# A change to a kernel

A Trainium2 kernel in raw Bass. Each change is traced through the code before it is run; then its result is given, and at the end why.

## The inputs

From the reference program:

~~~python
D_MODEL = 1024
BATCH = 1
SEQ = 512
DEPTH = 2
N_MIXERS = 2
N_A_LAYERS = (DEPTH + 1) // 2
N_B_LAYERS = DEPTH // 2
GDN_HEADS = 8
GDN_DK = 128
GDN_DV = 128
GDN_CONV = 4
GDN_CHUNK = 64
GDN_HK = GDN_HEADS * GDN_DK
GDN_HV = GDN_HEADS * GDN_DV
GDN_IN = 2 * GDN_HK + 2 * GDN_HV + 2 * GDN_HEADS
GDN_CONV_CH = 2 * GDN_HK + GDN_HV
DSW_GROUPS = ((128, 1), (512, 4), (2048, 16))
DSW_N_GROUPS = len(DSW_GROUPS)
DSW_HEADS = 8
DSW_DH = 64
DSW_HG = DSW_HEADS * DSW_DH
DSW_IN = 3 * DSW_N_GROUPS * DSW_HG
REL_BUCKETS = 32
REL_MAX_DIST = 2048
REL_HEADS = DSW_N_GROUPS * DSW_HEADS
FFN_HIDDEN = -(-8 * D_MODEL // (3 * 256)) * 256
RMS_EPS = 1e-6
HEAD_DIM = 64
ROPE_THETA = 10000.0
NORM_EPS = 1e-6
NEG = -1e30
BRANCH_W = D_MODEL // 2
N_BRANCH = 4
NSA_HEADS = BRANCH_W // HEAD_DIM
NSA_KV = 2
NSA_R = NSA_HEADS // NSA_KV
CMP_LEN = 32
CMP_STRIDE = 16
CMP_HIDDEN = 256
SEL_LEN = 64
SEL_TOPK = 16
NSA_WINDOW = 512
SEL_Q_CHUNK = 32
FORCE_BONUS = 1e3
SWA_KV = 2
Q_BLOCK = 128
def setup_inputs(seed=0):
    out = dict(first_inputs(seed))
    for name, value in second_inputs(seed + 1).items():
        if name != "x":
            out[name + "_2"] = value
    return out
def setup_inputs(seed=0):
    import zlib
    import numpy as np
    out = dict(_drawn_inputs(seed))
    spreads = {}
    factors = {'norm_mix': 2.973,
     'gdn_out_norm': 4.472,
     'dsw_q_norm': 27.738,
     'dsw_k_norm': 21.986,
     'swa_sinks_2': 200.0,
     'conv_b_2': 200.0,
     'conv_ln_b_2': 200.0,
     'ffn_conv_b_2': 69.671,
     'norm_ffn': 6.61,
     'rel_bias': 3.225,
     'norm_mix_pre_2': 4.893,
     'norm_mix_post_2': 28.946,
     'norm_ffn_pre_2': 13.969,
     'norm_ffn_post_2': 28.574,
     'nsa_cmp_pos_2': 60.165,
     'conv_ln_g_2': 64.0,
     'pool_scale_2': 11.294,
     'nsa_cmp_w1_2': 2.726}
    for name, (base, spread) in spreads.items():
        noise = np.random.default_rng([zlib.crc32(name.encode()), seed]).standard_normal(out[name].shape)
        drawn = base * np.exp(spread * noise) if base else spread * noise
        out[name] = jnp.asarray(drawn.astype(out[name].dtype))
    for name, factor in factors.items():
        out[name] = (out[name] * factor).astype(out[name].dtype)
    return out
~~~

## The kernel

This version passes the check below. Parts that the changes do not touch are left out, as marked.

~~~python
import math
from contextlib import ExitStack, contextmanager
import numpy as np
import concourse.bass as bass
from concourse import mybir
from concourse.alu_op_type import AluOpType as ALU
F32 = mybir.dt.float32
ACT = mybir.ActivationFunctionType
LOG_AND_EXP, GELU, SILU = 6, 11, 18
NEG_TOP = -3.0e38
AX = mybir.AxisListType
ds = bass.ds
P = 128
S = 512
D = 1024
KT = D // P
TT = S // P
EPS = 1e-6
# ... lines 19 to 24 stand in the diff
LEVELS = 7
WG, WH, WD = 3, 8, 64
# ... lines 27 to 31 left out
FT = F1 // P
BW = 512
IN2 = 3608
CMP_LEN, CMP_STRIDE, CMP_HID = 32, 16, 256
# ... lines 36 to 39 left out
BANK = 58
# ... lines 41 to 46 left out
def constant_tables():
    p = np.arange(P)
    row, col = p[:, None], p[None, :]
# ... lines 50 to 61 left out
    hot = []
# ... lines 63 to 71 left out
    for dil in (4, 16):
        per, i = P // (dil // 4), p % (P // (dil // 4))
        order += [(((dil * i + b * dil // 4 + p // per) % P)[:, None] == col) * 1.0 for b in range(4)]
        of_tile.append(((dil * i) // P)[:, None] == np.arange(4)[None, :])
    t["order"] = np.concatenate(order + of_tile, 1) * 1.0
    inv = (1.0 / (np.float32(10000.0) ** (np.arange(0, 64, 2, dtype=np.float32) / np.float32(64)))).astype(np.float32)
# ... lines 78 to 83 stand in the diff
    seen = [end[None, :] <= (i * P + row) for i in range(TT)]
    t["cmpadd"] = np.concatenate([np.where(m, 0.0, NEG) for m in seen], 1)
    t["cmpmul"] = np.concatenate(seen, 1) * 1.0
    t["poolinv"] = np.broadcast_to(
        np.concatenate([1.0 / np.minimum(np.arange(16) + 1, w) for w in POOLW]), (P, 64))
    return {k: np.ascontiguousarray(v, dtype=np.float32) for k, v in t.items()}
# ... lines 90 to 106 left out
class Core:
    def __init__(self, nc, ctx, ins, out):
# ... lines 109 to 116 left out
        sb = lambda name, shape: ctx.enter_context(nc.sbuf_tensor(name, shape, F32))
        self.banks = [[ctx.enter_context(nc.semaphore(f"bank{b}_{i}")) for i in range(BANK)] for b in range(2)]
# ... lines 119 to 126 left out
        self.ident = sb("ident", [P, P])
        self.ones = sb("ones", [P, P])
# ... lines 129 to 133 left out
        self.ps = ctx.enter_context(nc.psum_tensor("psum", [P, 8, 512], F32))
# ... lines 135 to 137 left out
    def const(self, name, rows=P):
        w = TABLES[name].shape[1]
        return self.ins["constants"][0:rows, PLACES[name]:PLACES[name] + w]
# ... lines 141 to 143 left out
    def stage(self, **buffers):
        self.turn ^= 1
        bank, used = self.banks[self.turn], self.banks[1 - self.turn]
        numbers = [s.num for s in used]
        assert numbers == list(range(numbers[0], numbers[0] + BANK))
        with ExitStack() as ctx:
            made = [ctx.enter_context(self.nc.sbuf_tensor(f"{k}_{self.nc.next_id()}", list(v), F32))
                    for k, v in buffers.items()]
            block = ctx.enter_context(self.nc.Block(no_gpsimd_drain=True))
            @block.gpsimd
            def _(pool):
                pool.sem_clear(range(numbers[0], numbers[-1] + 1))
            yield (block, list(bank), *made)
def stream_weights(sp, c, steps, loads, loaded, done, first=0, ahead=0):
# ... lines 158 to 182 left out
def set_up(c, ring, w_ab, resets, scalars):
    nc, ins = c.nc, c.ins
    rows = []
# ... lines 186 to 198 left out
    for layer in range(DEPTH):
        pos = ins["nsa_cmp_pos_2"]
        vectors(f"cmp_pos{layer}", (pos[layer, 0, :, :], pos[layer, 1, :, :]))
    loads, at = [], 0
# ... lines 203 to 206 left out
        for part, c0, w in parts:
# ... lines 208 to 219 left out
    with c.stage(x_rows=[P, TT, D]) as (block, sems, x_rows):
# ... lines 221 to 224 left out
        row, cond_rows = x_rows[:, 0, 0:512], c.slots[0][0:KT, 2 * D:2 * D + P]
# ... lines 226 to 322 left out
    def __init__(self, c, sems, rows=5, columns=7):
        self.c, self.rows, self.columns = c, rows, columns
# ... lines 325 to 366 left out
    def __init__(self, c, sems, diagonal, gain, shift=None, bank=0):
        self.c, self.diagonal, self.gain, self.shift, self.bank = c, diagonal, gain, shift, bank
# ... lines 369 to 393 left out
class RowStats:
    LAST = KT - 2
    def __init__(self, c, sems, square, total, bank):
        self.c, self.square, self.total, self.bank = c, square, total, bank
# ... lines 398 to 409 left out
        for j, part in enumerate(self.parts(pe)):
# ... lines 411 to 420 left out
    def root(self, act):
# ... lines 422 to 425 left out
        c.nc.scalar.activation(of, of, ACT.Exp, scale=-0.5).then_inc(self.rooted, 1)
# ... lines 427 to 439 left out
        self.loaded, self.done, self.freed, self.before = loaded, done, freed, before
# ... lines 441 to 444 left out
    def sync(self, sp, ahead=0):
# ... lines 446 to 467 left out
def project_out(c, layer, w, kt, moving, finish):
    with c.stage(square=[P, 2, S], total=[P, S]) as (block, sems, square, total):
        out = ProjectOut(c, lambda n: columns(w, n * P, P), kt, moving, sems[0:2], sems[2], sems[3])
        stats = RowStats(c, sems[4:8], square, total, FFN_BANK)
# ... lines 472 to 508 left out
        self.c, self.hidden, self.sums_in, self.sums_hidden, self.work = c, hidden, sums_in, sums_hidden, work
        self.loaded = sems[0:2]
        self.before = 0
# ... lines 512 to 515 left out
        at = {"b11": 0, "b21": 0, "b22": 1, "t3": 1}
# ... lines 517 to 524 left out
    def sync(self, sp, load_in, load_out, ahead=False):
# ... lines 526 to 574 left out
        c, nc, at = self.c, self.c.nc, slice(q * self.HALF, (q + 1) * self.HALF)
# ... lines 576 to 620 left out
        def products(s, bank, hidden, k0, kc, begin, end, folds, first=False):
# ... lines 622 to 742 left out
class LayerAhead:
    HALVES = 2 * ADA_FIRST
    def __init__(self, c, ctx, layer, tile, scratch):
        sb = lambda name, shape: ctx.enter_context(c.nc.sbuf_tensor(name, shape, F32))
        self.c, self.layer, self.scratch = c, layer, scratch
# ... lines 748 to 750 left out
        self.rows = sb("bias_rows_here", [WH, 4, 256])
    def take(self, sems, room):
        self.hot = room.rearrange("p j k n -> p (j k n)")[0:BUCKETS + 1, 0:1024].rearrange("p (g n) -> p g n", g=4)
# ... lines 754 to 786 left out
    def scale_rows(self, dve, q, u, part):
# ... lines 788 to 791 left out
        for at in (2 * part, 2 * part + 1):
            k = 4 * u + at
            row, col = self.tile[:, u, at:at + 1, :], c.cond[:, k:k + 1]
# ... lines 795 to 812 left out
        at, b = 4 * ADA_TILES * self.layer, c.column("b_ada") + 4 * ADA_TILES * self.layer
# ... lines 814 to 817 left out
def swiglu(c, layer, ahead=None):
    nc = c.nc
    w_in, w_out = c.ins["w_ffn_in"][layer, :, :], c.ins["w_ffn_out"][layer, :, :]
    with c.nc.sbuf_tensor(f"ffn_hidden{layer}", [P, FT, S], F32) as hidden:
        with c.stage(gate=[P, 2, S], up=[P, 2, S], total=[P, S], square=[P, 2, S], sums_in=[P, 3, KT // 2, S // 2],
# ... lines 823 to 829 left out
            stats = RowStats(c, sems[16:20], square, total, NORM_BANK)
# ... lines 831 to 863 left out
            def _(act):
                def gates(i, first=0):
# ... lines 866 to 948 left out
    with c.stage(x_rows=[P, TT, D]) as (block, sems, x_rows):
# ... lines 950 to 969 left out
def gdn_rows(c, layer, decay_rows, decay_cols, ring, w_ab, resets, scalars):
    nc = c.nc
    G, E, B = range(3)
    with c.stage(stacked=[P, S], work=[GH, 4, S], root=[P, S]) as (block, sems, stacked, work, root):
# ... lines 974 to 977 left out
        N, REST = len(ring), ADA_ROWS
        row = ring[1][:, 0, :]
# ... lines 980 to 992 left out
        def _(pe):
# ... lines 994 to 1003 left out
            pe.wait_ge(rows_stacked, 4)
# ... lines 1005 to 1014 left out
        def _(act):
# ... lines 1016 to 1018 left out
            link.do(nc.scalar.activation(scalars[:, 2:3], scalars[:, 0:1], ACT.Exp))
            nc.scalar.activation(scalars[:, 3:4], scalars[:, 2:3], ACT.Copy, scale=-1.0).then_inc(rate_ready, 1)
            act.wait_ge(sum_ready, 1)
            link.do(nc.scalar.activation(work[:, 1, :], work[:, 0, :], ACT.Abs))
# ... lines 1023 to 1039 stand in the diff
            norm.vector(dve)
            dve.wait_ge(c.rows_loaded, 96)
            dve.wait_ge(projected, 1)
            nc.vector.tensor_scalar(work[:, 0, :], c.ps[0:GH, 0, :], scalars[:, 1:2], None, ALU.add).then_inc(sum_ready, 1)
            dve.wait_ge(log_ready, 1)
# ... lines 1045 to 1059 stand in the diff
            ada.keep(dve, REST, row)
            ada.add_bias(dve, ADA_FIRST, REST)
# ... lines 1062 to 1068 left out
class HeadProducts(SevenProducts):
# ... lines 1070 to 1074 left out
        self.work = c.x[:, 6:8, :].rearrange("p a s -> p (a s)").rearrange("p (j n) -> p j n", j=4)
# ... lines 1076 to 1082 left out
        nc, b, at = self.c.nc, lambda j: self.block(self.c.slots[pair], j), n * 8 + 4 * pair
# ... lines 1084 to 1098 left out
    def multiply(self, pe, n, pair, which, first=False):
        c, nc, at = self.c, self.c.nc, n * 8 + 4 * pair
# ... lines 1101 to 1130 left out
        nc, p, at, step = self.c.nc, self.product, n * 8 + 4 * pair, n * 2 + pair
# ... lines 1132 to 1142 left out
    def combine_late(self, dve, n, pair, c1, c2):
        nc, p, at, step = self.c.nc, self.product, n * 8 + 4 * pair, n * 2 + pair
        u2, u3, u4 = (self.work[:, j, :] for j in range(3))
        far = slice(self.HALF, S)
# ... lines 1147 to 1149 left out
        dve.wait_ge(self.link, at + 4)
        self.put(c1, far, u4, p(self.P3))
# ... lines 1152 to 1158 stand in the diff
        kb = root[:, 1, :]
        (consts, freed, filtered, convolved, silued, squared, summed, rooted, normed,
         picked, spread, kb_ready, exponent, decayed, products, k_turned, v_turned, q_decayed, dve_link,
# ... lines 1162 to 1165 left out
        raw = [st[name][:, GH - 1, :] for name in ("qk", "lt", "kd")]
        def z(n):
# ... lines 1168 to 1174 stand in the diff
        def _(pool):
            seven.gpsimd(pool)
        @block.tensor
        def _(pe):
            def head(n, s, follow):
# ... lines 1180 to 1187 left out
                for t in range(2):
                    last = nc.tensor.matmul(c.ps[:, 4 + t, :], c.ones[:, :], square[:, t, :], start=True, stop=True)
                last.then_inc(summed, 1)
                if follow:
# ... lines 1192 to 1201 stand in the diff
                    seven.multiply(pe, n + 1, 1, (P1, P2))
                pe.wait_ge(normed, n * 2 + 2)
                for t in range(TT):
                    last = nc.tensor.transpose(c.ps[:, 5, t * P:(t + 1) * P], qkv[:, 1, t * P:(t + 1) * P], c.ident[:, :])
# ... lines 1206 to 1230 left out
            keep_busy(c, pe, 3, 2)
# ... lines 1232 to 1238 stand in the diff
                act.wait_ge(seven.combined, n * 8 + (8 if t == 2 else 4))
                nc.scalar.activation(two_qkv[:, s, t, :], raw[t], ACT.Copy,
                                     scale=c.vec[:, ds(n + (cw + 3 * 24 + t * GH), 1)]).then_inc(filtered, 1)
            def silu(n, s, t):
                act.wait_ge(convolved, n * 3 + (t + 1))
                nc.scalar.activation(two_qkv[:, s, t, :], two_qkv[:, s, t, :], ACT.Silu).then_inc(silued, 1)
# ... lines 1245 to 1251 stand in the diff
                filter_tile(n, s, 2)
                nc.scalar.activation(z(n), z(n), ACT.Silu)
            def head(n, s, follow):
                qkv = two_qkv[:, s, :, :]
# ... lines 1256 to 1262 left out
                for t in range(2):
                    nc.scalar.activation(root[:, t, :], c.ps[:, 4 + t, :], ACT.Ln, bias=c.eps[:, :]).then_inc(rooted, 1)
                for t in range(2):
                    act.wait_ge(rooted, n * 2 + t + 1)
                    nc.scalar.activation(root[:, t, :], root[:, t, :], ACT.Exp, scale=-0.5).then_inc(inverted, 1)
                act.wait_ge(spread, n + 1)
                nc.scalar.activation(st["qd"][:, ds(n, 1), :], c.ps[:, 6, :].unsqueeze(1), ACT.Exp).then_inc(grown_ready, 1)
                act.wait_ge(grown_ready, n + 1)
                nc.scalar.activation(st["ends"][:, ds(n, 1), :], st["qd"][:, ds(n, 1), GC - 1:S:GC], ACT.Copy).then_inc(ends_ready, 1)
                act.wait_ge(exponent, n + 1)
                nc.scalar.activation(decay, decay, ACT.Exp).then_inc(decayed, 1)
# ... lines 1274 to 1281 left out
        @block.vector
# ... lines 1283 to 1289 stand in the diff
                link = Links(dve, taps_link, base + tiles[0] * (GCONV - 2) if tiles[0] else base)
                for t in tiles:
                    dve.wait_ge(filtered, n * 3 + t + 1)
                    for back in range(1, GCONV):
                        ins = nc.vector.scalar_tensor_tensor(
# ... lines 1295 to 1356 left out
def gdn_core(c, layer, st, tt, uu):
# ... lines 1358 to 1360 left out
    with c.stage(levels=[P, LEVELS, P], masked=[P, 2, S], pairs=[P, 2, S], inner=[P, 2, S], scaled=[P, ADA_LATE, S],
                 stats=[P, 3, GH]) as (block, sems, levels, masked, pairs, inner, scaled, stats):
# ... lines 1363 to 1366 left out
        consts, t_begun = sems[28:30]
# ... lines 1368 to 1613 left out
        def _(dve):
# ... lines 1615 to 1626 left out
            def scale_row(i, k):
                half, at = k // (KT // 2), k % (KT // 2)
                to, row, col = scaled[:, ds(i, 1), :], tile[:, half, at:at + 1, :], c.cond[:, k:k + 1]
# ... lines 1630 to 1669 left out
            def normalise(n, f):
# ... lines 1671 to 1681 left out
                nc.vector.tensor_tensor(normed[:, f, :].rearrange("p (h d) -> p h d", d=P),
                                        c.ps[:, 2 + f, :].rearrange("p (h d) -> p h d", d=P),
                                        stats[:, 2, hs].unsqueeze(2).to_broadcast([P, HALF, P]), ALU.mult).then_inc(norm_ready, 1)
# ... lines 1685 to 1701 left out
def gated_deltanet(c, layer):
    nc = c.nc
    with ExitStack() as ctx:
        sb = lambda name, shape: ctx.enter_context(nc.sbuf_tensor(name, shape, F32))
        st = {"z": sb("silu_z", [P, GH, S]), "qd": sb("q_decayed", [P, GH, S]), "qk": sb("qk_decayed", [P, GH, S]),
              "lt": sb("l_transposed", [P, GH, S]), "kbg": sb("keys_beta_decay", [P, GH, S]),
# ... lines 1708 to 1714 stand in the diff
                gdn_rows(c, layer, rows, cols, ring, w_ab, resets, scalars)
            gdn_heads(c, st, rows, cols)
# ... lines 1717 to 1727 left out
class WindowProducts(SevenProducts):
    S1, S2, S3, S4 = 6, 7, 2, 0
    PLACE = {0: (1, 0), 1: (1, 1), 2: (0, 0), 3: (0, 1), 4: (1, 0), 6: (1, 1), 7: (0, 0)}
    def __init__(self, c, sems, h_of, work, raw):
        self.c, self.h_of, self.work, self.raw = c, h_of, work, raw
# ... lines 1733 to 1740 left out
        at = 4 * max(g - 1, 0)
# ... lines 1742 to 1748 left out
        nc, b, at = self.c.nc, lambda j: self.block(self.c.slots[m % 2], j), 4 * (m - 1)
# ... lines 1750 to 1754 left out
        nc, b, at = self.c.nc, lambda j: self.block(self.c.slots[m % 2], j), 4 * (m - 1)
# ... lines 1756 to 1758 left out
    def product(self, r):
        bank, half = self.PLACE[r]
# ... lines 1761 to 1767 left out
        c, nc, at, g = self.c, self.c.nc, 4 * (m - 1), m // (WH // 2)
# ... lines 1769 to 1790 left out
        nc, p, at = self.c.nc, self.product, 4 * (m - 1)
# ... lines 1792 to 1801 left out
        nc, p, at = self.c.nc, self.product, 4 * (m - 1)
# ... lines 1803 to 1812 left out
    for part in (1, 0, 2):
# ... lines 1814 to 1817 left out
def window_attention(c, layer, scratch, biases, o_groups, neg_max, sums, tile):
# ... lines 1819 to 1821 left out
    with c.stage(square=[P, 2, S], root=[P, 2, 8], key_root=[P, S], q_two=[P, 2, S], k_two=[P, 2, S], v_rows=[P, 2, TT, P],
                 probs=[P, 2, 2, 2 * P], probs_t=[P, 2, 4, P], gain=[P, 1], h_four=[P, KT, S],
# ... lines 1824 to 2110 left out
        def _(dve):
# ... lines 2112 to 2137 left out
            def scale_part(r):
# ... lines 2139 to 2145 left out
                for k in range(2 * b, 2 * b + 2):
                    col, row = c.cond[:, k:k + 1], tile[:, half, k % (KT // 2), :]
# ... lines 2148 to 2193 left out
    with c.stage(order=[P, WO + 8], mine=[P, 2, TT, 2, WH, TT], weights=[P, WG, TT, WH], top=[P, TT, WH], total=[P, TT, WH],
                 wide=[P, 2, WG, TT, 2, 64], part=[P, 3, S]) as (block, sems, order, mine, weights, top, total, wide, part):
        (consts, masked, ordered, dve_link, differed, exped, weighed, widened, spread, scaled, added, pool_added, next_cleared, x_back) = sems[:14]
# ... lines 2197 to 2291 left out
def dilated_attention(c, layer, ahead, scratch):
    nc = c.nc
    with ExitStack() as ctx:
        sb = lambda name, shape: ctx.enter_context(nc.sbuf_tensor(name, shape, F32))
        o_groups, o = sb("o_groups", [P, WG * 4, S]), sb("o_windows", [P, 4, S])
        neg_max, sums = sb("neg_max", [P, WG * 32]), sb("sums", [P, WG * 32])
        with nc.sbuf_tensor("biases", [P, WH, 4, P], F32) as biases:
# ... lines 2299 to 2301 left out
def layer_columns(w, layer, n0, n):
    return w.rearrange("l (k p) n -> p l k n", p=P)[:, ds(layer, 1), :, ds(n0, n)].rearrange("p l k n -> p (l k) n")
def layer_gain(c, name, layer):
    at = c.column(name)
    return lambda k: c.vec[:, ds(layer * KT + (at + k), 1)]
Q_A, KV_A, GATE_A, Q_D, KV_D, IN_B, IN_C = 0, 512, 1280, 1304, 1816, 2072, 3096
# ... lines 2308 to 2310 left out
QA0, QA1, KS, KW, VSW, KD, VD, QD0, QD1 = range(9)
# ... lines 2312 to 2316 left out
PLACE = {KD: 0, VD: 1, VSW: 2}
# ... lines 2318 to 2331 left out
    sems = c.next_sems()
# ... lines 2333 to 2342 left out
        self.c, self.sums_in, self.work, self.raw = c, sums_in, work, raw
# ... lines 2344 to 2356 left out
        nc, b, at = self.c.nc, lambda j: self.block(self.c.slots[slot], j), 4 * q
# ... lines 2358 to 2362 left out
        nc, b, at = self.c.nc, lambda j: self.block(self.c.slots[slot], j), 4 * q
# ... lines 2364 to 2374 left out
        c, nc, at = self.c, self.c.nc, 4 * q
# ... lines 2376 to 2395 left out
        nc, p, at = self.c.nc, self.product, 4 * q
# ... lines 2397 to 2412 left out
def attend(c, layer, gates, w1, o_nsa, o_swa, sums_in):
    nc, w_in = c.nc, c.ins["w_in_2"]
# ... lines 2415 to 2424 left out
    RING = 3
# ... lines 2426 to 2434 left out
    def gated_share(share, g, tiles):
        (br, pr, qt), n = tiles[0], len(tiles)
        at = br * 8 + g * 4
        if br == CMP:
            return share, gates[:, 0:n, at + 2 * pr:at + 2 * pr + 2].rearrange("p t a -> p a t")
        if n == 4:
            pairs = gates[:, qt, 8:24].rearrange("p (b x) -> p b x", b=2)[:, :, g * 4:g * 4 + 4].rearrange("p b (r a) -> p a b r", a=2)
            return share.rearrange("p a (b r) -> p a b r", b=2), pairs
        return share, gates[:, qt, at + 2 * pr:at + 2 * pr + 2 * n].rearrange("p (r a) -> p a r", a=2)
    with c.stage(w2=[P, 2, 2, 64], rope=[P, 2, S], band=[P, 2 * P], causal=[P, S],
                 cmpadd=[P, TT * NCMP], cmpmul=[P, TT * NCMP], sinks=[P, DEPTH * 8], minus_sinks=[P, DEPTH * 8],
# ... lines 2446 to 2470 stand in the diff
        @block.sync
        def _(sp):
# ... lines 2473 to 2475 left out
            def swap_halves(g, j):
                for i, t in enumerate(ROPED):
# ... lines 2478 to 2486 left out
                    sp.wait_ge(copied, g * NT + (t + 1))
# ... lines 2488 to 2494 stand in the diff
                    sp.dma_start(w1[half][64 * kv:64 * kv + 64, :, :],
                                 c.ins["nsa_cmp_w1_2"].rearrange("a v (l d) n -> d a v l n", d=64)
                                 [:, ds(layer, 1), kv, half * (CMP_LEN // 2):(half + 1) * (CMP_LEN // 2), :]
                                 .rearrange("d a l n -> d (a l) n")).then_inc(compress_loaded, 16)
# ... lines 2499 to 2504 left out
                    swap_halves(g, j)
# ... lines 2506 to 2517 stand in the diff
            for g in range(GROUPS):
# ... lines 2519 to 2526 left out
                for i, t in enumerate(ROPED):
# ... lines 2528 to 2537 left out
                    nc.gpsimd.tensor_tensor(cross[:, n % 2, :], raw[:, t, :], rope[:, 0, :], ALU.mult).then_inc(turned_with_cos, 1)
# ... lines 2539 to 2541 left out
        def _(pe):
# ... lines 2543 to 2546 left out
            def project(g, j, tiles=None):
                if tiles is None or tiles[0] == STEPS[j][0]:
                    pe.wait_ge(loaded[j % 2], g * ROUND[j % 2] + (FIRST[j % 2] if j < 2 else ROUND[j % 2]))
                if j == 2:
                    pe.wait_ge(gates_ready, 1)
# ... lines 2552 to 2565 left out
            def turn_values(g):
                for i, t in enumerate((VSW, VD)):
                    pe.wait_ge(copied, g * NT + (t + 1))
                    for tt in range(TT):
                        last = nc.tensor.transpose(c.ps[:, 4 + i, tt * P:(tt + 1) * P], raw[:, t, tt * P:(tt + 1) * P], c.ident[:, :])
                    last.then_inc(v_turned, 1)
# ... lines 2572 to 2588 stand in the diff
                        for kv in range(2):
                            r = slice(64 * kv, 64 * kv + 64)
# ... lines 2591 to 2612 left out
            pe.wait_ge(kc_loaded, 64)
# ... lines 2614 to 2620 left out
            turn_gates()
            compress()
# ... lines 2623 to 2629 stand in the diff
                    project(g, 2, (KD, VD))
                else:
# ... lines 2632 to 2708 left out
        def _(act):
            def const(dst, src):
                act.dma_start(dst, src).then_inc(consts, 16)
            const(rope[:, 0, :], c.const("cos"))
            const(rope[:, 1, :], c.const("sin"))
# ... lines 2714 to 2719 stand in the diff
                      c.ins["nsa_cmp_w2_2"].rearrange("a v (f p) n -> p a v f n", p=P)[:, ds(layer, 1), kv, :, :]
                      .rearrange("p a f n -> p (a f) n"))
            act.sem_inc(turned_copied, RING)
            act.sem_inc(o_copied, 1)
            act.wait_ge(consts, CONSTS)
            nc.scalar.activation(minus_sinks[:, :], sinks[:, :], ACT.Copy, scale=-1.0).then_inc(sink_negated, 1)
            for g in range(GROUPS):
# ... lines 2727 to 2733 stand in the diff
                for t in STEPS[j]:
                    if t in (KS, KD):
                        act.wait_ge(seven.combined, 4 * (2 * g + (t == KD) + 1))
                    if t in (KS, KW, KD, VD):
                        at = 4 * g + (KS, KW, KD, VD).index(t)
                        nc.scalar.activation(relay[:, at:at + 1], c.eps[:, :], ACT.Copy).then_inc(copied, 1)
                        continue
# ... lines 2741 to 2746 stand in the diff
            copy_projected(0, 1)
            act.wait_ge(hid_turned, 1)
            nc.scalar.activation(hidden_t[:, :, :, :].rearrange("p a b n -> p (a b n)"), c.ps[:, 2, 0:4 * GROUPS * NCMP],
                                 ACT.Gelu_apprx_tanh).then_inc(hid_back, 1)
            load_table(nc, act, LOG_AND_EXP)
            for g in range(GROUPS):
                for j in range(2 if g == 0 else 0, 3):
                    copy_projected(g, j)
                def copy_sums(o):
                    for pr in range(2):
                        nc.scalar.activation(o[:, ds(g * 2 + pr, 1), :], c.ps[:, 6 + pr, :], ACT.Copy).then_inc(o_copied, 1)
                for t in range(NR + 2):
                    if t >= 2:
                        u = t - 2
                        w, tiles = rounds[u]
                        rows, n, at = min(w, P), len(tiles) * key_tiles(w), 2 * (u % RING)
                        act.wait_ge(turned, g * NR + (u + 1 + RING))
                        act.wait_ge(attended, g * NR + (u + 1))
                        nc.scalar.activation(probs_t[0:rows, u % 2, :, 0:n, :],
                                             c.ps[0:rows, at:at + 2, 0:n * P].rearrange("p a (j n) -> p a j n", j=n),
                                             ACT.Copy).then_inc(turned_copied, 1)
# ... lines 2768 to 2770 left out
                    if t < NR:
# ... lines 2772 to 2774 left out
                        for a in range(2):
                            for i in range(len(tiles)):
                                st = stats[:, :, t % RING, a, i:i + 1]
                                last = nc.scalar.activation(probs[:, t % RING, a, i * w:(i + 1) * w],
                                                            c.ps[:, 2 * (t % RING) + a, i * w:(i + 1) * w], ACT.Exp,
                                                            scale=(-1.0 if negated(t) else 1.0), bias=st[:, 0, :], accum_out=st[:, 1, :])
                        last.then_inc(exped, 1)
                        if t >= NSA_ROUNDS:
                            rest = stats[:, 3, t % RING, :, 0:2]
                            nc.scalar.activation(rest, rest, ACT.Exp).then_inc(sink_ready, 1)
                    if t == 0:
                        for i in range(2):
                            act.wait_ge(v_turned, g * 2 + (i + 1))
                            nc.scalar.activation(v_rows[:, i, :, :], c.ps[:, 4 + i, :].rearrange("p (t n) -> p t n", t=TT),
                                                 ACT.Copy).then_inc(v_ready, 1)
# ... lines 2790 to 2794 left out
        def _(dve):
# ... lines 2796 to 2798 left out
            dve.wait_ge(consts, CONSTS)
            dve.wait_ge(sink_negated, 1)
            dve.wait_ge(kc_copied, GROUPS)
            line = raw[:, 0, :]
            strided = bass.AP(tensor=line.tensor, offset=line.offset,
                              ap=[list(line.ap[0]), [1, CMP_LEN], [S, GROUPS], [CMP_STRIDE, NCMP]])
# ... lines 2805 to 2812 stand in the diff
            dve.wait_ge(cmp_done, 1)
            nc.vector.tensor_copy(k_all[:, :], c.ps[:, 2, 0:GROUPS * NCMP])
            nc.vector.tensor_copy(v_all[:, :, :].rearrange("p g n -> p (g n)"), c.ps[0:NCMP, 2, P:2 * P]).then_inc(all_ready, 1)
            dve.wait_ge(all_ready, 1)
            for g in range(GROUPS):
                dve.wait_ge(o_copied, g * 4 + 1)
                nc.vector.tensor_copy(k_cmp[:, :], k_all[:, ds(g * NCMP, NCMP)])
                nc.vector.tensor_copy(v_cmp[:, :], v_all[:, ds(g, 1), :].rearrange("p a n -> p (a n)")).then_inc(cmp_ready, 1)
# ... lines 2821 to 2837 left out
                dve.wait_ge(causal_ready, 2)
                for t in range(NR + 1):
# ... lines 2840 to 2873 left out
                    if t >= 1:
# ... lines 2875 to 2885 left out
                        if br != SWA and n > 1:
# ... lines 2887 to 2890 left out
                            ins = nc.vector.tensor_tensor(p, p, st[:, 2, :, :].unsqueeze(3).to_broadcast([P, 2, n, w]), ALU.mult)
# ... lines 2892 to 2900 left out
                        if br == CMP:
# ... lines 2902 to 2904 left out
                            ins = nc.vector.tensor_tensor(p, p, cmpmul[:, 0:NCMP].unsqueeze(1).to_broadcast([P, 2, NCMP]), ALU.mult)
                        ins.then_inc(weighed, 1)
class SevenSteps(SevenProducts):
    def __init__(self, c, sems, loaded, done, sums_in, work):
        self.c, self.loaded, self.done, self.sums_in, self.work = c, loaded, done, sums_in, work
# ... lines 2910 to 2917 left out
    def operand(self, name, k):
        N = KT // 2
# ... lines 2920 to 2978 left out
def conv_pool_gates(c, layer, o_conv, o_pool, gates, sums_in):
    nc, w_in, w_gate = c.nc, c.ins["w_in_2"], c.ins["w_gate_2"]
    CT = BW // P
    PAD, PPAD = CONVW - 1, POOLW[-1] - 1
    GLU, POOL, SEVEN, STEPS = CT, CT // 2, 20, 22
    FIRST_GATE = GLU + POOL
    with c.stage(padded=[P, CT, PAD + S], windows=[P, 2, PPAD + S], poolinv=[P, 64],
                 sig=[P, 2, S], w_mix=[P, CT, P], work=[P, 3, S // 2]) as (
            block, sems, padded, windows, poolinv, sig, w_mix, work):
        square, root = padded, sig[:, 0, :]
# ... lines 2989 to 3086 left out
        def _(act):
# ... lines 3088 to 3101 left out
            def copy_mix(t):
                act.wait_ge(mixed, t + 1)
                nc.scalar.activation(o_pool[:, t, :], c.ps[:, 6 + t % 2, :], ACT.Copy,
                                     scale=c.vec[:, ds(layer * CT + (c.column("pool_scale_2") + t), 1)]).then_inc(mix_copied, 1)
# ... lines 3106 to 3169 left out
class AddNormed:
# ... lines 3171 to 3174 left out
    def __init__(self, c, sems, out, gain, square, total, diagonal, next_norm=True):
# ... lines 3176 to 3267 left out
    def finish_vector(self, dve):
# ... lines 3269 to 3272 left out
        def scale(k):
# ... lines 3274 to 3395 left out
    N, BANK, POOL = KT // 2 - 1, 5, 4
# ... lines 3397 to 3413 left out
        nc.scalar.activation(self.z(n), y, ACT.Copy, scale=self.post(n)).then_inc(self.late_kept, 1)
# ... lines 3415 to 3441 left out
    at = (2 * D if n < KT // 2 else 0) + n % 2 * D
# ... lines 3443 to 3448 left out
    with c.stage(square=[P, 2, 3, HS], total=[P, 3, HS], diagonal=[P, 2, HS]) as (block, sems, square, total, diagonal):
# ... lines 3450 to 3643 left out
        with c.stage(raw=[P, 2, 2, S], u=[P, 2, 2, S], square=[P, 2, 3, S], total=[P, 3, S], root=[P, S],
                     sums_hidden=[P, 3, FT // 2, S // 2], work=[P, 3, S // 2]) as (
                block, sems, raw, u, square, total, root, sums_hidden, work):
# ... lines 3647 to 3731 left out
    for layer in range(DEPTH):
# ... lines 3733 to 3771 left out
~~~

## The check

Each version is built for the chip and then run in the instruction-level simulator with its race detector on. The run must end, and the outputs must be finite and agree with the reference within bounds. A version can fail by a data race, a semaphore race, a deadlock, NaN or inf, wrong values, a read of memory that it has not written, or a refusal by the build. The simulator fills memory that was never written with NaN and refuses most reads of bytes that still belong to an earlier tile.

## Change 1, to the kernel above

~~~diff
--- before.py
+++ after.py
@@ -19,6 +19,7 @@
 NEG = -1e30
 DEPTH = 2
 GH, GDK, GCONV, GC = 8, 128, 4, 128
+BETA_ROWS = slice(32, 40)
 GHK = GH * GDK
 GCH = 3 * GHK
 NCH = S // GC
@@ -78,6 +79,7 @@
     ang = np.arange(S, dtype=np.float32)[None, :] * inv[p % 32][:, None]
     t["cos"] = np.cos(ang)
     t["sin"] = np.sin(ang) * np.where(p % 64 < 32, -1.0, 1.0)[:, None]
+    t["gatefold"] = (row % 32 == np.arange(24)[None, :]) * 1.0
     t["swap"] = ((row // 64 == col // 64) & ((row - col) % 64 == 32)) * 1.0
     t["band"] = np.concatenate([np.where(col > row, 0.0, NEG), np.where(col <= row, 0.0, NEG)], 1)
     end = np.arange(NCMP) * CMP_STRIDE + CMP_LEN - 1
@@ -1023,17 +1025,18 @@
             link.do(nc.scalar.activation(work[:, 1, :], work[:, 1, :], ACT.Exp, scale=-1.0))
             nc.scalar.activation(work[:, 1, :], work[:, 1, :], ACT.Ln, bias=1.0).then_inc(log_ready, 1)
             act.wait_ge(scanned, 1)
-            nc.scalar.activation(decay_rows[:, E, :], decay_rows[:, G, :], ACT.Exp).then_inc(e_ready, 1)
+            nc.scalar.activation(decay_rows[0:GH, E, :], decay_rows[0:GH, G, :], ACT.Exp).then_inc(e_ready, 1)
             act.wait_ge(rest_ready, 1)
             act.wait_ge(cleared, 1)
             nc.scalar.activation(stacked[96:96 + GH, :], work[:, 3, :], ACT.Exp).then_inc(rows_stacked, 1)
             act.wait_ge(projected, 1)
-            nc.scalar.activation(decay_rows[:, B, :], c.ps[64:64 + GH, 1, :], ACT.Sigmoid).then_inc(beta_ready, 1)
+            nc.scalar.activation(decay_rows[0:GH, B, :], c.ps[64:64 + GH, 1, :], ACT.Sigmoid).then_inc(beta_ready, 1)
             act.wait_ge(beta_ready, 1)
-            nc.scalar.activation(stacked[32:32 + GH, :], decay_rows[:, B, :], ACT.Copy).then_inc(rows_stacked, 1)
+            nc.scalar.activation(stacked[32:32 + GH, :], decay_rows[0:GH, B, :], ACT.Copy).then_inc(rows_stacked, 1)
+            nc.scalar.activation(decay_rows[BETA_ROWS, B, :], decay_rows[0:GH, B, :], ACT.Copy)
             act.wait_ge(be_ready, 1)
             nc.scalar.activation(stacked[64:64 + GH, :], work[:, 2, :], ACT.Copy).then_inc(rows_stacked, 1)
-            nc.scalar.activation(stacked[0:GH, :], decay_rows[:, G, :], ACT.Copy).then_inc(rows_stacked, 1)
+            nc.scalar.activation(stacked[0:GH, :], decay_rows[0:GH, G, :], ACT.Copy).then_inc(rows_stacked, 1)
         @block.vector
         def _(dve):
             link = Links(dve, dve_link)
@@ -1045,15 +1048,15 @@
             link.do(nc.vector.scalar_tensor_tensor(work[:, 0, :], work[:, 0, :], 0.0, work[:, 1, :], ALU.max, ALU.add))
             dve.wait_ge(rate_ready, 1)
             link.do(nc.vector.tensor_scalar(work[:, 0, :], work[:, 0, :], scalars[:, 3:4], None, ALU.mult))
-            nc.vector.tensor_tensor_scan(decay_rows[:, G, :], resets[:, :], work[:, 0, :], 0.0,
+            nc.vector.tensor_tensor_scan(decay_rows[0:GH, G, :], resets[:, :], work[:, 0, :], 0.0,
                                          ALU.mult, ALU.add).then_inc(scanned, 1)
             dve.wait_ge(scanned, 1)
-            g = decay_rows[:, G, :].rearrange("h (n t) -> h n t", t=GC)
+            g = decay_rows[0:GH, G, :].rearrange("h (n t) -> h n t", t=GC)
             nc.vector.tensor_tensor(work[:, 3, :].rearrange("h (n t) -> h n t", t=GC),
                                     g[:, :, GC - 1:GC].to_broadcast([GH, NCH, GC]), g, ALU.subtract).then_inc(rest_ready, 1)
             dve.wait_ge(e_ready, 1)
             dve.wait_ge(beta_ready, 1)
-            nc.vector.tensor_tensor(work[:, 2, :], decay_rows[:, B, :], decay_rows[:, E, :], ALU.mult).then_inc(be_ready, 1)
+            nc.vector.tensor_tensor(work[:, 2, :], decay_rows[0:GH, B, :], decay_rows[0:GH, E, :], ALU.mult).then_inc(be_ready, 1)
             dve.wait_ge(turned, 1)
             nc.vector.tensor_copy(decay_cols[:, :, :].rearrange("p t (q h) -> p t q h", h=GH),
                                   c.ps[:, 2, :].rearrange("p (t q n) -> p t q n", t=TT, q=4)[:, :, :, 0:GH])
@@ -1152,7 +1155,7 @@
 def gdn_heads(c, st, decay_rows, decay_cols):
     nc = c.nc
     G, E, B = range(3)
-    with c.stage(two_qkv=[P, 2, 3, S], root=[P, 2, S], picks=[GH, 2, P], hot=[GH, GH], chunkmask=[P, P]) as (
+    with c.stage(two_qkv=[P, 2, 3, S], root=[P, 2, S], picks=[BETA_ROWS.stop, 2, P], hot=[BETA_ROWS.stop, GH], chunkmask=[P, P]) as (
             block, sems, two_qkv, root, picks, hot, chunkmask):
         square = root
         decay = root[:, 0, :].rearrange("p (t n) -> p t n", t=TT)
@@ -1168,7 +1171,8 @@
             return st["z"][:, ds(n, 1), :].rearrange("p a s -> p (a s)")
         @block.sync
         def _(sp):
-            sp.dma_start(hot[:, :], c.const("hot8", GH)).then_inc(consts, 16)
+            for at in (slice(0, GH), BETA_ROWS):
+                sp.dma_start(hot[at, :], c.const("hot8", GH)).then_inc(consts, 16)
             sp.dma_start(chunkmask[:, :], c.const("chunkmask")).then_inc(consts, 16)
             seven.sync(sp)
         @block.gpsimd
@@ -1192,10 +1196,10 @@
                     seven.multiply(pe, n + 1, 0, (P6, P7, P4))
                 else:
                     keep_busy(c, pe, 3, 2)
-                pe.wait_ge(picked, n + 1)
+                pe.wait_ge(picked, n * 2 + 2)
                 pe.wait_ge(rooted, n * 2 + 1)
-                for r, bank in ((G, 6), (B, 4)):
-                    last = nc.tensor.matmul(c.ps[:, bank, :], picks[:, s, :], decay_rows[:, r, :], start=True, stop=True)
+                for r, bank, at in ((G, 6, slice(0, GH)), (B, 4, BETA_ROWS)):
+                    last = nc.tensor.matmul(c.ps[:, bank, :], picks[at, s, :], decay_rows[at, r, :], start=True, stop=True)
                 last.then_inc(spread, 1)
                 if follow:
                     seven.multiply(pe, n + 1, 0, (P5, P3))
@@ -1232,7 +1236,7 @@
         @block.scalar
         def _(act):
             cw = c.column("gdn_conv")
-            act.wait_ge(consts, 32)
+            act.wait_ge(consts, 48)
             def filter_tile(n, s, t):
                 if t == 0:
                     act.wait_ge(freed, n + 1)
@@ -1245,7 +1249,8 @@
             def begin(n, s):
                 filter_tile(n, s, 0)
                 filter_tile(n, s, 1)
-                nc.scalar.activation(picks[:, s, :], c.ones[0:GH, :], ACT.Copy, scale=hot[:, ds(n, 1)]).then_inc(picked, 1)
+                for at in (slice(0, GH), BETA_ROWS):
+                    nc.scalar.activation(picks[at, s, :], c.ones[at, :], ACT.Copy, scale=hot[at, ds(n, 1)]).then_inc(picked, 1)
                 load_table(nc, act, SILU)
                 silu(n, s, 0)
                 silu(n, s, 1)
@@ -1283,7 +1288,7 @@
         def _(dve):
             cw = c.column("gdn_conv")
             dve.sem_inc(freed, 2)
-            dve.wait_ge(consts, 32)
+            dve.wait_ge(consts, 48)
             def convolve(n, s, tiles):
                 qkv = two_qkv[:, s, :, :]
                 base = n * TAPS_LINKS
@@ -1708,7 +1713,7 @@
               "kd": sb("keys_to_end", [P, GH, S]), "vb": sb("values_beta", [P, GH, S]),
               "ends": sb("decay_of_chunks", [P, GH, NCH])}
         ring = [st[name][:, :, :] for name in ("z", "qd", "qk", "lt", "kbg", "kd", "vb")]
-        with nc.sbuf_tensor("decay_rows", [GH, 3, S], F32) as rows, nc.sbuf_tensor("decay_cols", [P, TT, 4 * GH], F32) as cols:
+        with nc.sbuf_tensor("decay_rows", [BETA_ROWS.stop, 3, S], F32) as rows, nc.sbuf_tensor("decay_cols", [P, TT, 4 * GH], F32) as cols:
             with (nc.sbuf_tensor("w_decay", [P, KT, 2 * GH], F32) as w_ab, nc.sbuf_tensor("resets", [GH, S], F32) as resets,
                   nc.sbuf_tensor("decay_scalars", [GH, 4], F32) as scalars):
                 set_up(c, ring, w_ab, resets, scalars)
@@ -2446,25 +2451,25 @@
                  raw=[P, NT, S], turned_q=[P, 7, S], cross=[P, 2, S], blocks=[P, CMP_LEN, 64], fold=[P, 64],
                  hidden=[P, 2, CMP_HID], hidden_t=[P, 2, 2, GROUPS * NCMP], k_all=[P, GROUPS * NCMP],
                  v_all=[NCMP, GROUPS, 64], k_cmp=[P, NCMP], v_cmp=[NCMP, 64], v_rows=[P, 2, TT, P],
-                 probs=[P, RING, 2, S], probs_t=[P, 2, 2, TT, P], stats=[P, 4, RING, 2, TT], gate_w=[P, KT, 24],
-                 work=[P, 3, S // 2], relay=[P, 8]) as (
+                 probs=[P, RING, 2, S], probs_t=[P, 2, 2, TT, P], stats=[P, 4, RING, 2, TT], gate_w=[P, KT, 32],
+                 gate_fold=[P, 24], work=[P, 3, S // 2], relay=[P, 8]) as (
             block, sems, w2, rope, band, causal, cmpadd, cmpmul, sinks, minus_sinks, raw, roped, cross, blocks, fold,
-            hidden, hidden_t, k_all, v_all, k_cmp, v_cmp, v_rows, probs, probs_t, stats, gate_w, work, relay):
+            hidden, hidden_t, k_all, v_all, k_cmp, v_cmp, v_rows, probs, probs_t, stats, gate_w, gate_fold, work, relay):
         (w0_loaded, w1_loaded, consts, projected, copied, crossed, turned_with_cos, rotated, v_turned, v_ready,
          blocks_ready, hid_done, hid_ready, cmp_done, cmp_ready, scored, masked, topped, maxed, exped, sink_ready,
          summed, inverse_ready, weighed, turned, turned_copied, attended, o_copied, sink_negated, whole_seen,
          kc_done, kc_copied, hid_turned, hid_back, all_ready, fold_ready) = sems[:36]
         swap_landed = sems[36:39]
         norm = Norm(c, sems[39:43], None, layer_gain(c, "norm_mix_pre_2", layer), bank=NORM_BANK)
-        kc_loaded, compress_loaded, gates_done, squashed, gates_turned, gates_ready, gate_w_loaded, share_ready, causal_ready = sems[43:52]
-        gate_rows = raw[0:24, QD0, :]
+        kc_loaded, compress_loaded, gates_done, parts_copied, gates_turned, gates_ready, gate_w_loaded, share_ready, causal_ready = sems[43:52]
+        gate_rows = raw[:, QD0, :]
         loaded = (w0_loaded, w1_loaded)
         seven = AttendProducts(c, sems[52:58], sums_in, work, raw)
         kc_weights = compressed_weights(c)
         after = c.next_sems()
         ahead = SevenSteps(c, after[CONV_SUMS], (after[LOAD0], after[LOAD1]), None, sums_in, None)
         assert (w0_loaded.num, w1_loaded.num, kc_loaded.num) == tuple(sems[i].num for i in (LOAD0, LOAD1, KC_LOADED))
-        CONSTS = 16 * 8
+        CONSTS = 16 * 9
         SWAP = 16 * 4
         FIRST = (16 * DMAS[0], 16 * DMAS[1])
         ROUND = (16 * (DMAS[0] + DMAS[2]), 16 * (DMAS[1] + DMAS[3]))
@@ -2488,7 +2493,8 @@
                     for block_of in range(4):
                         to, at = 32 * block_of, 32 * (block_of ^ 1)
                         sp.dma_start(roped[to:to + 32, i, :], raw[at:at + 32, t, :]).then_inc(swap_landed[i % 3], 16)
-            sp.dma_start(gate_w[:, :, :], layer_columns(w_in, layer, GATE_A, 24)).then_inc(gate_w_loaded, 16)
+            sp.wait_ge(fold_ready, 1)
+            sp.dma_start(gate_w[:, :, 0:24], layer_columns(w_in, layer, GATE_A, 24)).then_inc(gate_w_loaded, 16)
             load(0, 1)
             for kv in range(2):
                 for half in range(2):
@@ -2506,12 +2512,14 @@
             first_conv_weights(c, sp, layer, projected, GROUPS * 4 + 1)
         @block.gpsimd
         def _(pool):
+            nc.gpsimd.memset(gate_w[:, :, :], 0.0).then_inc(fold_ready, 1)
+            pool.wait_ge(fold_ready, 1)
             nc.gpsimd.memset(blocks[:, :, GROUPS * NCMP:64], 0.0).then_inc(fold_ready, 1)
-            pool.wait_ge(fold_ready, 1)
+            pool.wait_ge(fold_ready, 2)
             nc.gpsimd.tensor_copy(fold[0:64, :], c.ident[0:64, 0:64]).then_inc(fold_ready, 1)
-            pool.wait_ge(fold_ready, 2)
+            pool.wait_ge(fold_ready, 3)
             nc.gpsimd.tensor_copy(fold[64:P, :], c.ident[64:P, 64:P]).then_inc(fold_ready, 1)
-            pool.wait_ge(fold_ready, 3)
+            pool.wait_ge(fold_ready, 4)
             nc.gpsimd.memset(causal[:, 0:S - P], 0.0).then_inc(causal_ready, 1)
             pool.wait_ge(consts, CONSTS)
             nc.gpsimd.tensor_copy(causal[:, S - P:S], band[:, P:2 * P]).then_inc(causal_ready, 1)
@@ -2572,17 +2580,19 @@
             def gate_products():
                 pe.wait_ge(gate_w_loaded, 16)
                 for k in range(KT):
-                    last = nc.tensor.matmul(c.ps[0:24, 2, :], gate_w[:, k, :], c.h[:, k, :], start=(k == 0), stop=(k == KT - 1))
+                    part = slice(32 * (k % 4), 32 * (k % 4) + 32)
+                    last = nc.tensor.matmul(c.ps[part, 2, :], gate_w[:, k, :], c.h[:, k, :], start=(k < 4), stop=(k >= KT - 4))
                 last.then_inc(gates_done, 1)
             def turn_gates():
-                pe.wait_ge(squashed, 1)
+                pe.wait_ge(parts_copied, 1)
+                pe.wait_ge(consts, CONSTS)
                 for t in range(TT):
-                    last = nc.tensor.transpose(c.ps[:, 3, t * 24:(t + 1) * 24], gate_rows[:, t * P:(t + 1) * P], c.ident[0:24, 0:24])
+                    last = nc.tensor.matmul(c.ps[:, 3, t * 24:(t + 1) * 24], gate_rows[:, t * P:(t + 1) * P], gate_fold[:, :], start=True, stop=True)
                 last.then_inc(gates_turned, 1)
             def compress():
                 pe.wait_ge(consts, CONSTS)
                 pe.wait_ge(compress_loaded, 64)
-                pe.wait_ge(fold_ready, 3)
+                pe.wait_ge(fold_ready, 4)
                 pe.wait_ge(blocks_ready, 1)
                 for pos in range(0, CMP_LEN, 2):
                     for odd in range(2):
@@ -2623,7 +2633,7 @@
             for g in range(GROUPS):
                 project(g, 1)
                 if g == 0:
-                    pe.wait_ge(squashed, 1)
+                    pe.wait_ge(parts_copied, 1)
                     fold_hidden()
                     project(g, 2, (VSW,))
                     compressed_keys()
@@ -2714,6 +2724,7 @@
             const(band[:, :], c.const("band"))
             const(cmpadd[:, :], c.const("cmpadd"))
             const(cmpmul[:, :], c.const("cmpmul"))
+            const(gate_fold[:, :], c.const("gatefold"))
             const(sinks[:, :], c.ins["swa_sinks_2"].rearrange("l h -> (l h)").partition_broadcast(P))
             for kv in range(2):
                 const(w2[:, kv, :, :],
@@ -2727,7 +2738,7 @@
                 act.wait_ge(kc_done, g + 1)
                 nc.scalar.activation(raw[:, g, :], c.ps[:, 6 + g, :], ACT.Copy).then_inc(kc_copied, 1)
             act.wait_ge(gates_done, 1)
-            nc.scalar.activation(gate_rows, c.ps[0:24, 2, :], ACT.Sigmoid).then_inc(squashed, 1)
+            nc.scalar.activation(gate_rows, c.ps[:, 2, :], ACT.Copy).then_inc(parts_copied, 1)
             act.wait_ge(blocks_ready, 1)
             def copy_projected(g, j):
                 act.wait_ge(projected, g * 4 + (j + 3))
@@ -2741,6 +2752,8 @@
                     nc.scalar.activation(raw[:, t, :], c.ps[:, BANK_OF[t], :], ACT.Copy,
                                          scale=(0.125 if t in WIDE else 1.0)).then_inc(copied, 1)
             copy_projected(0, 0)
+            act.wait_ge(gates_turned, 1)
+            nc.scalar.activation(gates[:, :, :], c.ps[:, 3, 0:TT * 24].rearrange("p (t n) -> p t n", t=TT), ACT.Sigmoid).then_inc(gates_ready, 1)
             act.wait_ge(hid_done, 1)
             nc.scalar.activation(hidden[:, :, :], c.ps[:, 6:8, 0:CMP_HID], ACT.Copy).then_inc(hid_ready, 1)
             load_table(nc, act, GELU)
@@ -2805,8 +2818,6 @@
             nc.vector.tensor_tensor(blocks[:, :, 0:GROUPS * NCMP].rearrange("p l (g n) -> p l g n", g=GROUPS), strided,
                                     c.vec[:, ds(layer * CMP_LEN + pos_at, CMP_LEN)].unsqueeze(2).unsqueeze(3)
                                     .to_broadcast([P, CMP_LEN, GROUPS, NCMP]), ALU.add).then_inc(blocks_ready, 1)
-            dve.wait_ge(gates_turned, 1)
-            nc.vector.tensor_copy(gates[:, :, :], c.ps[:, 3, 0:TT * 24].rearrange("p (t n) -> p t n", t=TT)).then_inc(gates_ready, 1)
             dve.wait_ge(hid_done, 1)
             seven.sum_h(dve)
             seven.combine_pair(dve, 0, projected, 4, KS)
~~~

### Trace

1. Hunks in order.
- `BETA_ROWS = slice(32, 40)` is added.
- Table `gatefold` is added, [128, 24].
- `gdn_rows`: `decay_rows` is indexed `[0:GH]`, and one ACT copy to rows 32:40 of plane B is added.
- `gdn_heads`: `picks` and `hot` get 40 partitions, `hot` takes two DMAs, the `consts` waits become 48, `picked` counts two per head, and the B matmul reads partitions 32:40.
- `decay_rows` gets 40 partitions.
- `attend`: `gate_w` is 32 wide, `gate_fold` is added, `gate_rows` is all of `raw[:, QD0, :]`, and `squashed` becomes `parts_copied`. CONSTS is 144, and a `gate_w` memset shifts `fold_ready` by one.
- Gate products go to four quadrants of bank 2. Bank 3 gets four folding matmuls. The Sigmoid, already on ACT, moves behind the fold, `gates_ready` moves to ACT, and the DVE copy is removed.

2. The new copy `activation(decay_rows[BETA_ROWS, B, :], decay_rows[0:GH, B, :], ACT.Copy)` carries no increment. Is its input ready? It stands after `act.wait_ge(beta_ready, 1)`, which the Sigmoid raises. The only concurrent access is the DVE multiply, a read of rows 0:8. Its output partition differs from its input partition, as in the `stacked[32:32+GH]` copy. Its reader is the PE in the next stage. Two later ACT instructions raise `rows_stacked`, which reaches 4 only when they finish, and ACT is strict FIFO. PE waits for 4 in `gdn_rows`, so the write is ordered before every later PE read.

3. All printed uses of `decay_rows` in `gdn_rows` now take 8 partitions, matching `resets` and `work` [8, ...]. Rows 8:31 are unwritten. The only readers shown in `gdn_heads` are `decay_rows[0:8, G]` and `decay_rows[32:40, B]`, so no NaN enters.

4. `hot`: two DMAs of [8, 8] plus chunkmask give 48. ACT and DVE both wait 48. Rows 0:8 and 32:40 both hold the one-hot table. Any other wait on `consts` in the omitted lines cannot be checked.

5. `picks`: head 0 increments twice, giving 2, and PE waits `n * 2 + 2` = 2. Head 3: 8 and 8. Head 7: 16 and 16. If ACT runs one head ahead the count is larger, which satisfies the older wait truthfully. For the second activation, input `c.ones[32:40]`, scale `hot[32:40, n]` and output `picks[32:40, s]` all start at 32. Slot reuse follows the same begin/head pacing as before, since both matmuls precede the same `spread` increment.

6. The matmuls: G has K=8 at partition 0 and writes bank 6; B has K=8 at partition 32 for both operands and writes bank 4. These are different row tiles, which may run concurrently. The PSUM page of the Trainium skill makes two row tiles in one bank × quadrant a collision. Here the banks are 6 and 4, so they never meet. `rooted >= 2n+1` shows ACT has finished reading bank 4. One increment on the last matmul suffices, because the skill's TensorE page has matmuls completing in program order. The value is beta of head n broadcast, from an identical copy.

7. `gate_w`: the Pool memset raises `fold_ready` to 1, and SP waits 1 before the DMA into columns 0:24. Can another increment meet that 1? Pool waits 1 before the blocks memset, then 2, 3, 4, so each value has a single source. Pool needs nothing from SP for the memset, so there is no cycle. PE reads columns 24:31 after `gate_w_loaded`, which follows the memset through SP. The DMA shapes agree: [128, 8, 24] each side. `compress` waits 4, after both fold copies.

8. Gate products. k=0: partitions 0:32, start. k=3: 96:128, start. k=4: 0:32, accumulates with stop. k=7: 96:128, stop. Does one start clear another's bits? By the skill's PSUM page the zero region is bank × written quadrant, and each start owns one quadrant, so no. M=32 fills each quadrant and K=128 keeps one row tile; column tiles may share a bank. Columns 24:31 of the weights are zero, so partitions 24:31 of each quadrant are zero rather than NaN.

9. Does bank 2 or `raw` slot 7 hold live data in partitions 24 and up? The old product began a group in bank 2's quadrant 0 at the same place, and its ACT read was followed by the same reuse. The next bank 2 writers are `fold_hidden` and the compressed products, after `parts_copied`. Slot 7 next receives the projected QD0. The printed kc reads use slots 0 and 1. `STEPS` is left out, so its exact step rests on the unseen table. Swap DMAs wait on `copied` and read projected tiles.

10. Fold: `lhsT = gate_rows[:, t*P:(t+1)*P]` is [128, 128] and `rhs = gate_fold` is [128, 24]. Output [m, n] sums partitions n, n+32, n+64, n+96, which is exactly the eight-k sum. Four starts hit bank 3 at columns 0, 24, 48, 72; they clear bits, not data, and none accumulates later. The operand waits are `parts_copied` and all constants.

11. Constants: cos, sin, band, cmpadd, cmpmul, gatefold, sinks and two w2 make nine, and 16 × 9 = 144. ACT issues all before any wait shown.

12. Sigmoid on ACT: input [128, 4, 24] of bank 3, output `gates` of the same shape. Sigmoid after summation is the correct order. Only Copy stands between the old and new Sigmoid positions, and `load_table(GELU)` comes later, so no explicit table load intervenes.

13. Deadlock? ACT does `parts_copied`, `blocks_ready`, `copy_projected(0, 0)` (needs `projected` 3), then `gates_turned`. PE issues `turn_gates()` before `compress()`, needing `parts_copied` and constants. `blocks_ready` comes from DVE, which waits on `kc_copied`, raised earlier by ACT. Does step 0 need `seven.combined`? DVE combines KS with `projected` 4, step 1, so KS belongs to step 1. PE's later `project(0, 2)` needs `gates_ready`, raised before ACT waits on `hid_done`. No cycle follows. The issue of step 0's projection stands in omitted lines.

14. Removing the DVE copy drops its `gates_turned` wait. Who orders DVE reads of `gates` now? `gated_share` scales by a softmax sum accumulated in ACT's Exp, so its reader must follow an `exped` increment. That ACT instruction sits behind the Sigmoid in the FIFO. Step 2 projections also wait `gates_ready` on PE, ordering scores after it. The exact use is left out.

15. Bank 3 read by ACT against others: PE writes between `turn_gates` and `gates_ready` are `compress` (banks 6, 7 as ACT reads them) and `project(0, 1)`. DVE could collide only through step 1 products. With the old DVE copy, PE was held from bank 3 by the same `gates_ready` wait at j == 2, so the protected window keeps its closing line.

16. Space: `picks`, `hot` and `decay_rows` grow in partitions only. `attend` grows 256 + 96 bytes per partition; the total cannot be formed.

17. Weighing: counts, quadrants and waits agree. The riskiest new access is the ACT write of `gates` read elsewhere, closed by `last.then_inc(exped, 1)` behind it on ACT, and by `pe.wait_ge(gates_ready, 1)`. Remaining doubt lies in omitted waits and free space. The forecast is a pass.

Verdict before the run: it passes the check (chance of passing: 82 in 100).

### Result

The version passed the check. It also gave the right result on a Trainium2 chip.

## Why change 1 passed

A near version failed with a data race:

~~~text
RaceCondition: Single-core race (core 0)
READ(weight_slot1) without proper synchronization with prior op WRITE(weight_slot1) which is Pool instruction #468, but this READ is only synchronized with Pool instructions through #465.
Prior Instruction I-10226 :  PL TensorTensor wait:S[bank0_1]>=64 out=[dt.float32@weight_slot1_set+3072:[[4096, 128], [1, 512]]] in=[dt.float32@weight_slot1_set+1024:[[4096, 128], [1, 512]], dt.float32@weight_slot1_set+1536:[[4096, 128], [1, 512]]] op=AluOpType.add  update:S[bank0_57]++1
[cut]
~~~

From that version to this one:

~~~diff
--- before.py
+++ after.py
@@ -2463,5 +2463,4 @@
         norm = Norm(c, sems[39:43], None, layer_gain(c, "norm_mix_pre_2", layer), bank=NORM_BANK)
         kc_loaded, compress_loaded, gates_done, parts_copied, gates_turned, gates_ready, gate_w_loaded, share_ready, causal_ready = sems[43:52]
-        gate_w_cleared = sems[BANK - 1]
         gate_rows = raw[:, QD0, :]
         loaded = (w0_loaded, w1_loaded)
@@ -2495,5 +2494,5 @@
                         to, at = 32 * block_of, 32 * (block_of ^ 1)
                         sp.dma_start(roped[to:to + 32, i, :], raw[at:at + 32, t, :]).then_inc(swap_landed[i % 3], 16)
-            sp.wait_ge(gate_w_cleared, 1)
+            sp.wait_ge(fold_ready, 1)
             sp.dma_start(gate_w[:, :, 0:24], layer_columns(w_in, layer, GATE_A, 24)).then_inc(gate_w_loaded, 16)
             load(0, 1)
@@ -2514,11 +2513,12 @@
         @block.gpsimd
         def _(pool):
-            nc.gpsimd.memset(gate_w[:, :, :], 0.0).then_inc(gate_w_cleared, 1)
+            nc.gpsimd.memset(gate_w[:, :, :], 0.0).then_inc(fold_ready, 1)
+            pool.wait_ge(fold_ready, 1)
             nc.gpsimd.memset(blocks[:, :, GROUPS * NCMP:64], 0.0).then_inc(fold_ready, 1)
-            pool.wait_ge(fold_ready, 1)
+            pool.wait_ge(fold_ready, 2)
             nc.gpsimd.tensor_copy(fold[0:64, :], c.ident[0:64, 0:64]).then_inc(fold_ready, 1)
-            pool.wait_ge(fold_ready, 2)
+            pool.wait_ge(fold_ready, 3)
             nc.gpsimd.tensor_copy(fold[64:P, :], c.ident[64:P, 64:P]).then_inc(fold_ready, 1)
-            pool.wait_ge(fold_ready, 3)
+            pool.wait_ge(fold_ready, 4)
             nc.gpsimd.memset(causal[:, 0:S - P], 0.0).then_inc(causal_ready, 1)
             pool.wait_ge(consts, CONSTS)
@@ -2593,5 +2593,5 @@
                 pe.wait_ge(consts, CONSTS)
                 pe.wait_ge(compress_loaded, 64)
-                pe.wait_ge(fold_ready, 3)
+                pe.wait_ge(fold_ready, 4)
                 pe.wait_ge(blocks_ready, 1)
                 for pos in range(0, CMP_LEN, 2):
~~~

The easiest place to break is the new zeroing of `gate_w`. It needs a signal to SP before the DMA into `gate_w[:, :, 0:24]`.

The near version used `gate_w_cleared = sems[BANK - 1]`. With `BANK = 58` that is index 57, which already belongs to `AttendProducts(c, sems[52:58], ...)`. The message shows this second use: Pool TensorTensor I-10226, writing `weight_slot1_set`, updates `S[bank0_57]`. The memset added one extra count there. A wait counting Pool's sums could therefore pass one update early, and the reader was ordered only through Pool #465, not #468. The cut message does not show that wait, so this path is likely rather than printed.

The passing version uses `fold_ready` instead. The memset raises it to 1, and `pool.wait_ge(fold_ready, 1)` precedes the next increment. SP waits 1, Pool's later waits become 2, 3 and 4, and `compress` waits 4. Index 57 again counts only the products' own work.

The deciding rule comes from the code and the message: one semaphore with two uses makes a count stand for the wrong instruction where its waits do not count the increments of both.

The folded gate sum also holds. Each `start` owns one 32-partition quadrant of bank 2, and the PSUM page clears bits per bank and quadrant.

The trace in hindsight. The forecast was right. Step 7 decided it: it recounted `fold_ready` as 1 to 4, found a single source for each value, and found no cycle between SP and Pool. Recounted: nine constants give 144, `picked` reaches 16 at head 7, and slot 7 is `QD0`.

Steps 4, 9, 13, 14 and 15 lean partly on left-out lines: other `consts` waits, `STEPS`, the issue of step 0's projection, the readers of `gates`, and the users of bank 3. Step 16 could not form the space total. The simulator pass settles that the build fits, and that no race or deadlock arose there. The chip result is right as well.

To carry over. When a change adds a signal, check that its semaphore index lies outside every slice handed to a helper, here `sems[52:58]`. When it reuses a counter instead, shift every wait on that counter that covers an increment after the added one.
